# A change to a kernel

A Trainium2 kernel in raw Bass. Each change is traced through the code before it is run; then its result is given, and at the end why.

## The inputs

From the reference program:

~~~python
D_MODEL = 2048
BATCH = 1
SEQ = 256
DEPTH = 2
HEAD_DIM = 128
ATTN_WIDTH = D_MODEL // 2
N_Q_HEADS = ATTN_WIDTH // HEAD_DIM
N_KV_HEADS = max(1, N_Q_HEADS // 4)
GQA_GROUP = N_Q_HEADS // N_KV_HEADS
KV_WIDTH = N_KV_HEADS * HEAD_DIM
WINDOW = 128
BLOCK = 128
GMLP_WIDTH = D_MODEL - ATTN_WIDTH
GMLP_HEAD_DIM = 128
N_GMLP_HEADS = GMLP_WIDTH // GMLP_HEAD_DIM
CHUNK = 128
IN_WIDTH = ATTN_WIDTH + 2 * KV_WIDTH + 2 * GMLP_WIDTH
D_FF = 5632
CONV_WIDTH = 3
ROPE_THETA = 10000.0
EPS = 1e-6
MASK_VALUE = -1e30
DEPTH_2 = 1
CTX_LEN = 256
GRID_W = 64
N_MOD = 6
D_MIX = D_MODEL
HY_W = D_MIX // 2
HY_GROUPS = 8
HY_ORDER = 2
HY_PROJ = (HY_ORDER + 1) * HY_W
HY_CONV = 3
HY_POS_EMB = 33
HY_FILT_H = 64
HY_TARGET = 1e-2
HY_FAST = 0.3
HY_SLOW = 1.5
SSD_W = D_MIX - HY_W
SSD_HEADDIM = 64
SSD_HEADS = SSD_W // SSD_HEADDIM
SSD_GROUPS = 2
SSD_HPG = SSD_HEADS // SSD_GROUPS
SSD_STATE = 128
SSD_CONV = 3
SSD_CHUNK = 128
SSD_XBC = SSD_W + 2 * SSD_GROUPS * SSD_STATE
def setup_inputs(seed=0):
    out = dict(first_inputs(seed))
    for name, value in second_inputs(seed + 1).items():
        if name != "x":
            out[name + "_2"] = value
    return out
def setup_inputs(seed=0):
    import zlib
    import numpy as np
    out = dict(_drawn_inputs(seed))
    spreads = {}
    factors = {'norm1_g': 3.058,
     'q_norm_g': 8.0,
     'k_norm_g': 8.0,
     'sink': 8.0,
     'sgu_ln_g': 8.0,
     'sgu_ln_b': 8.0,
     'b_s': 7.067,
     'attn_out_g': 5.664,
     'sgu_out_g': 5.943,
     'norm2_g': 5.311,
     'conv_b': 8.0,
     'ctx_2': 6.403,
     'c_ctx_2': 8.0,
     'norm1_w_2': 11.172,
     'hy_conv_b_2': 37.171,
     'filt_freq_2': 2.672,
     'hy_norm_w_2': 56.856,
     'ssd_conv_b_2': 64.0,
     'ssd_d_2': 64.0,
     'ssd_norm_w_2': 56.0,
     'norm2_w_2': 11.215}
    for name, (base, spread) in spreads.items():
        noise = np.random.default_rng([zlib.crc32(name.encode()), seed]).standard_normal(out[name].shape)
        drawn = base * np.exp(spread * noise) if base else spread * noise
        out[name] = jnp.asarray(drawn.astype(out[name].dtype))
    for name, factor in factors.items():
        out[name] = (out[name] * factor).astype(out[name].dtype)
    return out
~~~

## The kernel

This version passes the check below. Parts that the changes do not touch are left out, as marked.

~~~python
import math
import numpy as np
D, TOK, TT, P = 2048, 256, 2, 128
KT = D // P
CH = 512
NS = 4
HD, NQ, NKV = 128, 8, 2
DFF = 5632
FT = DFF // P
NPAIR = DFF // CH
EPS = 1e-6
HYW = SSW = 1024
HY_EMB, HY_HID = 33, 64
NH, PH = 16, 64
# ... lines 15 to 46 left out
def program(nc, t, out):
# ... lines 48 to 54 left out
    def sb(name, shape, dtype=F32, at=None):
        size = 4 * int(np.prod(shape[1:]))
        if at is None:
            at = base[0]
            base[0] = at + (size + 31) // 32 * 32
        return nc.alloc_sbuf_tensor_at(name, shape, dtype, offset=at), at
    def sbt(name, shape, dtype=F32, at=None):
        return sb(name, shape, dtype, at)[0]
    x_sb = sbt("x_sb", [P, TT, D])
    raw, lo, hi, at_raw, at_hi = [], [], [], [], []
# ... lines 65 to 72 left out
    ident = sbt("ident_sb", [P, P])
# ... lines 74 to 98 left out
    scale2 = sbt("scale2", [P, 3, KT])
    c_parts, c_ss, c_rstd = sbt("c_parts", [P, TT, 4]), st("c_ss", TT), st("c_rstd", TT)
    dt_b = sbt("dt_b", [P, 32], at=at_band + 1280)
    a_log = sbt("a_log", [P, 32], at=at_band + 1408)
    d_res = sbt("d_res", [P, NH], at=at_band + 1792)
# ... lines 104 to 111 stand in the diff
        nonlocal a
        r = sbt(name, shape, dtype, a)
        a += 4 * int(np.prod(shape[1:]))
# ... lines 115 to 178 left out
    hc_h = sbt("hc_h", [P, KT, TOK], F32R, at(64))
    hc_f = sbt("hc_f", [P, KT, TOK], at=at(48))
    hc_l = sbt("hc_l", [P, KT, TOK], F32R, at(48))
# ... lines 182 to 208 left out
    FC = 256
# ... lines 210 to 220 left out
    g_rows = [sbt(f"g_rows{i}", [P, D], at=at(104)) for i in range(2)]
    g_diags = [sbt(f"g_diag{i}", [P, 4, P], at=(at_junk2, at_sum0)[i]) for i in range(2)]
    g_diag = g_diags[0]
    hid_h = sbt("hid_h", [P, KT, TOK], F32R, at(32))
    hid_l = sbt("hid_l", [P, KT, TOK], F32R, at(48))
    n2_f = sbt("n2_f", [P, KT, TOK], at=at(32))
    y2 = [sbt(f"y2_{i}", [P, TT, CH], at=at(88 + 4 * i)) for i in range(2)]
    res_t = [sbt(f"res_t{i}", [P, TT, CH], at=at(80 + 4 * i)) for i in range(2)]
    f_norm = sbt("f_norm", [P, D], at=at(64))
    y_sum = [sbt(f"y_sum{i}", [P, TT, CH], at=at((96, 100, 72, 76)[i])) for i in range(4)]
# ... lines 231 to 236 left out
    ps = lambda n: nc.alloc_psum_tensor(n, [P, CH], F32)
    acc = [[ps(f"acc{p}{i}") for i in range(TT)] for p in range(2)]
    tb = [ps(f"turn{i}") for i in range(2)]
    side = [ps("side0"), ps("side1")]
    sem = nc.alloc_semaphore
    w_loaded = [[sem(f"w_loaded{s}_{h}") for h in range(2)] for s in range(NS)]
    w_hi = [[sem(f"w_hi{s}_{h}") for h in range(2)] for s in range(NS)]
    w_lo = [[sem(f"w_lo{s}_{h}") for h in range(2)] for s in range(NS)]
    w_free = [[sem(f"w_free{s}_{h}") for h in range(2)] for s in range(NS)]
    acc_free = [sem(f"acc_free{p}") for p in range(2)]
    t_full = [sem(f"t_full{b}") for b in range(2)]
    t_free = [sem(f"t_free{b}") for b in range(2)]
# ... lines 249 to 252 left out
    ctx_n, gate_full, gate_rows = sem("ctx_n"), sem("gate_full"), sem("gate_rows")
# ... lines 254 to 262 left out
    ada_post, ada_mod = sem("ada_post"), sem("ada_mod")
# ... lines 264 to 274 left out
    side_full = [sem(f"side_full{b}") for b in range(2)]
    side_free = [sem(f"side_free{b}") for b in range(2)]
    gate2_s, ssd_sq, mix_s = sem("gate2_s"), sem("ssd_sq"), sem("mix_s")
# ... lines 278 to 284 stand in the diff
    O_END = [max(n for n in range(16) if O_SEQ[n][0] == c) for c in range(4)]
    O_ORDER = [["p0", "p1", "p2", "p3", "p4", "p5", "p6", "a0", "p7", "p8", "p9", "p10", "p11", "a1", "p12", "p13", "p14", "p15"]]
    O_ADA = {5: (0, 0), 6: (0, 1), 10: (1, 0), 11: (1, 1)}
    UP_ORDER = ["p0", "p1", "p2", "a0", "p3", "p4", "p5", "p6", "a1", "p7"]
    def spread(after, first):
        order = []
        for n in range(11):
            order.append(f"p{n}")
            if n in after:
                order.append(f"a{first + after.index(n)}")
# ... lines 295 to 303 left out
    ADA_LAYER, ADA_SINGLE, ADA_UP = 9, 2, 4
# ... lines 305 to 307 left out
    PRODUCT_AT, ADA_AT, UP_AT, at_ = {}, {}, [], 0
# ... lines 309 to 332 left out
    UL = U_UP + 4 * NPAIR
    assert UL % 2 == 0
    ACC, counts = {}, [1, 1]
    for l in range(2):
        uses_ = [(("in", c), c + l, 1) for c in range(7)] + [(("o", c), c + 1 + l, 1) for c in range(4)]
# ... lines 338 to 351 left out
        count, last = {"in": (4, 7), "o": (16, 1), "dn": (DN, 4)}[stage]
# ... lines 353 to 382 left out
    DT = 3
    SHARED = 4
    FIRST = [0, 4, 8, 12] + [13 + 5 * c for c in range(8)]
    OUT0 = FIRST[-1] + 5
    OUT = [(0, 2), (0, 3), (1, 2), (1, 3), (0, 0), (0, 1), (1, 0), (1, 1)] + [(c, k) for c in (2, 3) for k in range(4)]
    OUT_FIRST = [min(n for n in range(16) if OUT[n][0] == c) for c in range(4)]
    OUT_LAST = [max(n for n in range(16) if OUT[n][0] == c) for c in range(4)]
# ... lines 390 to 401 left out
    def mlp_product(n):
        return mlp_at(f"p{n}") if n < 32 else MLP_L + mlp_at(f"p{n - 32}")
# ... lines 404 to 411 left out
    def ring(n, q=0):
        return n % NS, q * (MLP_L // NS) + (R2 + n // NS)
# ... lines 414 to 425 left out
    for n in list(range(3)) + list(HY_CH):
        streams = "xc" if n < 3 else "x"
# ... lines 428 to 438 left out
    MLP_U = UL + 2 + len(order) // 2
# ... lines 440 to 448 left out
    for z, pairs in enumerate(Z_PAIRS):
        for m, p in enumerate(pairs):
            if p < 2:
                uses[p].append(("Z", z, m))
    for c in range(4):
        uses[c % 2].append(("out", c))
    USES = {u: (p, counts[p] + i) for p in range(2) for i, u in enumerate(uses[p])}
    MLP_A = [counts[p] + len(uses[p]) for p in range(2)]
# ... lines 457 to 461 left out
        side_uses[b] += [("conv", o, c) for o in range(2) for c in range(2)]
        side_uses[b] += (["root"], [])[b]
    SIDE = [{u: k for k, u in enumerate(side_uses[b])} for b in range(2)]
# ... lines 465 to 470 stand in the diff
    def dt_view(w, h):
        return w[:, 2 * h, 0:256].rearrange("p (k n) -> p k n", n=32)
    def conv_buffers(n, s):
# ... lines 474 to 478 left out
    def table_rows(l):
        r0, pairs = 0, []
        for name, n in (("norm1_g", 16), ("norm2_g", 16), ("attn_out_g", 8), ("sgu_out_g", 8)):
            pairs.append((staged[r0:r0 + n, 0], layer_rows(name, l, n)))
            r0 += n
        pairs.append((staged[r0:r0 + 8, 0], t["b_s"][ds(l, 1)].rearrange("o h p -> (o h) p")))
        pairs.append((staged[0:88, 1], layer_rows("conv_b", l, 88)))
# ... lines 486 to 491 left out
    def _(sp):
        def piece(src, s, r, n=4):
            for h in range(2):
                ks = slice(2 * h, min(2 * h + 2, n))
                sp.wait_ge(w_free[s][h], r)
# ... lines 497 to 500 left out
        sp.dma_start(ident[:], t["ident"]).then_inc(ident_in, 16)
# ... lines 502 to 591 left out
        def filter_load(s):
            o, ch = s // 4, slice(s % 4 * FC, (s % 4 + 1) * FC)
            sp.wait_ge(flt_taps, s)
            w3 = t["filt_w3_2"][0].rearrange("k (o d n) -> k o d n", o=2, d=2)
            sp.dma_start(flt_w[:], w3[:, o, :, ch]).then_inc(flt_in, 16)
            sp.dma_start(flt_decay[:], t["decay"][:, :, ch]).then_inc(flt_in, 16)
            sp.dma_start(flt_b[s % 2][:], t["hy_bias_2"][:, o, ch].to_broadcast([P, FC])).then_inc(flt_in, 16)
# ... lines 599 to 610 left out
        for j, (col, _, _) in enumerate(CHUNKS):
            if j == DT:
                s, r = ring(FIRST[j])
                for h in range(2):
                    sp.wait_ge(w_free[s][h], r)
# ... lines 616 to 632 left out
        for n in (2, 3):
            for h in range(2):
                sp.wait_ge(w_free[ring(OUT0 + n)[0]][h], ring(OUT0 + n)[1])
# ... lines 636 to 660 left out
        for i in range(TT):
            for c in range(4):
                sp.wait_ge(final_s, 4 * i + c + 1)
# ... lines 664 to 691 left out
    def _(act_):
        def split_hi(s, r, n=4):
            for h in range(2):
                ks = slice(2 * h, min(2 * h + 2, n))
                act_.wait_ge(w_loaded[s][h], r * 16)
                nc.scalar.activation(hi[s][:, ks], raw[s][:, ks], ACT.Copy).then_inc(w_hi[s][h], 1)
# ... lines 698 to 707 left out
        def layer_tables(l):
            act_.wait_ge(t_full[0], unit(l, U_TAB)[1])
            nc.scalar.activation(table[:, 0:T_CB], tb[0][:, 0:T_CB], ACT.Copy)
            nc.scalar.activation(table[:, T_CB:T_CW], tb[0][:, P:P + 88], ACT.Copy).then_inc(t_free[0], 1)
            act_.wait_ge(t_full[1], unit(l, U_TAB)[1])
            nc.scalar.activation(table[:, T_CW:].rearrange("p (k f) -> p k f", k=3),
                                 tb[1][:, 0:3 * P].rearrange("p (k f) -> p k f", k=3)[:, :, 0:88], ACT.Copy).then_inc(t_free[1], 1)
# ... lines 715 to 729 left out
        def whole_hi(names, full, dst, kt0):
            for i, u in enumerate(names):
                b, k = UNITS[u]
                act_.wait_ge(t_free[b], k + 1)
                two = slice(kt0 + 2 * i, kt0 + 2 * i + 2)
# ... lines 735 to 769 left out
        for l in range(2):
# ... lines 771 to 787 left out
            for c in range(7):
# ... lines 789 to 835 left out
                sl, r = product_place(l, "in", c, 3)
# ... lines 837 to 839 left out
                for i in range(TT):
# ... lines 841 to 844 left out
                    elif c < 3:
                        nc.scalar.activation(qk[:, i, 4 * c - 4:4 * c].rearrange("p h d -> p (h d)"), src[:], ACT.Copy, scale=root).then_inc(acc_free[p], 1)
                    else:
                        dst = gv if c < 5 else gu
                        o = CH * ((c - 3) % 2)
                        nc.scalar.activation(dst[:, i, o:o + CH], src[:], ACT.Gelu_apprx_tanh, scale=root).then_inc(acc_free[p], 1)
# ... lines 851 to 878 left out
            def gate_values(sl, r):
                act_.wait_ge(w_free[sl][1], r + 1)
                for k in range(TT):
                    nc.scalar.activation(y[1][:, k], acc[l][k][:], ACT.Copy, scale=x_rstd[:, k:k + 1]).then_inc(acc_free[l], 1)
            def up_pair(j, before, off, rb, i, q0, total):
# ... lines 884 to 886 left out
                def product_done(n):
                    sl, r = up_place(off, rb, f"p{n}")
                    act_.wait_ge(w_free[sl][1], r + 1)
# ... lines 890 to 901 left out
                for k in range(TT):
                    nc.scalar.activation(y[0][:, k], acc[1 - l][k][:], ACT.Copy, scale=x_rstd[:, k:k + 1]).then_inc(acc_free[1 - l], 1)
# ... lines 904 to 912 left out
            def act_hi(i):
                ks = slice(4 * DN_KT[i], 4 * DN_KT[i] + 4)
                nc.scalar.activation(ah[:, ks], act[:, ks], ACT.Copy).then_inc(ah_s, 1)
# ... lines 916 to 944 left out
        def split_hi2(n, q=0):
            s, r = ring(n, q)
            for h in range(2):
                act_.wait_ge(w_loaded[s][h], r * 16)
                v = (lambda w: dt_view(w, h)) if n == FIRST[DT] else lambda w: w[:, 2 * h:2 * h + 2]
                nc.scalar.activation(v(hi[s]), v(raw[s]), ACT.Copy).then_inc(w_hi[s][h], 1)
# ... lines 951 to 964 left out
        def back2(n, s):
            for i in range(back_units((n, s))):
# ... lines 967 to 970 left out
                else:
                    nc.scalar.activation(conv_dest(n, s, i), tb[b][:], ACT.Silu if n < 3 else ACT.Copy).then_inc(t_free[b], 1)
        split_hi2(2)
        act_.wait_ge(rstd, 18)
        nc.scalar.activation(x_n[:, 0], x_sb[:, 0], ACT.Copy, scale=x_rstd[:, 0:1]).then_inc(xn_ready, 1)
        split_hi2(3)
        whole_features([("x", i) for i in range(8)], in_f, in_h)
        for j in range(12):
            for n, s in pieces_of(j):
# ... lines 980 to 1001 left out
                if (j, s) == (SHARED + 1, 1):
                    act_.wait_ge(side_full[0], SIDE[0]["cum"] + 1)
                    nc.scalar.activation(dt_cum[:].rearrange("p t h -> p (t h)"), side[0][:, 0:P], ACT.Exp).then_inc(side_free[0], 1)
                if j == SHARED + 2 and s % 2 == 1:
                    for g in range(2):
                        act_.wait_ge(side_full[g], SIDE[g]["state", s // 2] + 1)
                        nc.scalar.activation(states[:, s // 2, g * CH:(g + 1) * CH], side[g][:], ACT.Copy).then_inc(side_free[g], 1)
            sl, r = ring(pieces_of(j)[-1][0])
            if j == DT:
                p, _ = USES["in", DT, "c"]
                act_.wait_ge(dt_ctx_s, 1)
                nc.scalar.activation(dt_T[:, 1], acc[p][0][0:32, 0:TOK], ACT.Copy).then_inc(acc_free[p], 1)
                p, _ = USES["in", DT, "x"]
                act_.wait_ge(w_free[sl][1], r + 1)
                nc.scalar.activation(dt_T[:, 0], acc[p][0][0:32, 0:TOK], ACT.Copy).then_inc(acc_free[p], 1)
                continue
            act_.wait_ge(w_free[sl][1], r + 1)
            for st_ in ("xc" if j < SHARED else "x"):
                p, k = USES["in", j, st_]
                for i in range(TT):
# ... lines 1022 to 1024 left out
                    else:
                        cols = 256 if (j, st_) == (2, "c") else CH
                        a = nc.scalar.activation(conv_buffers(j, st_)[0][:, i, 0:cols], acc[p][i][:, 0:cols], ACT.Copy)
                a.then_inc(acc_free[p], 1)
# ... lines 1029 to 1044 left out
        for i in range(4):
            b, k = UNITS["g", i]
            act_.wait_ge(t_full[b], k)
            nc.scalar.activation(g_rows[0][:, i * CH:(i + 1) * CH], tb[b][:], ACT.Copy).then_inc(t_free[b], 1)
# ... lines 1049 to 1070 left out
        def scaled_chunk(c):
            for u in (2 * c, 2 * c + 1):
                b, k = UNITS["n2", u]
                act_.wait_ge(t_full[b], k)
                for f in range(2):
                    kt = 2 * u + f
                    a = nc.scalar.activation(n2_f[:, kt], tb[b][:, f * TOK:(f + 1) * TOK], ACT.Copy, scale=scale2[:, 2, kt:kt + 1])
                a.then_inc(t_free[b], 1)
        for n in range(16):
            if n >= 2:
                split_hi2(OUT0 + n + 2)
            if n in OUT_LAST:
                x_squares2(OUT_LAST.index(n) + 1, OUT_LAST.index(n))
            if n - 3 in OUT_LAST:
                scaled_chunk(OUT_LAST.index(n - 3))
        scaled_chunk(3)
        for i in range(8):
            act_.wait_ge(n2_s, i + 1)
            for kt in (2 * i, 2 * i + 1):
                a = nc.scalar.activation(in_h[:, kt], n2_f[:, kt], ACT.Identity, bias=mod[:, 48 + kt, 0:1])
# ... lines 1091 to 1097 stand in the diff
                    for h in range(2):
                        act_.wait_ge(w_loaded[s][h], r * 16)
                        nc.scalar.activation(hi[s][:, 2 * h:2 * h + 2], raw[s][:, 2 * h:2 * h + 2], ACT.Copy).then_inc(w_hi[s][h], 1)
# ... lines 1101 to 1115 stand in the diff
                    act_.wait_ge(ada_mod, q + ADA_GATE)
                    for f in range(4):
                        kt = q * 4 + (4 * ADA_GATE + f)
                        a = nc.scalar.activation(g_diag[:, f], ident[:], ACT.Copy, scale=mod[:, ds(kt, 1), 0])
                    a.then_inc(gdiag_s, 1)
                if n == MLP_ROWS:
                    act_.wait_ge(gate_full, q + 1)
                    nc.scalar.activation(g_rows[1][:, ds(q * CH, CH)], side[1][:], ACT.Copy).then_inc(gate_rows, 1)
# ... lines 1124 to 1127 left out
    def _(dve):
        def split_lo(s, r, n=4):
            for h in range(2):
                ks = slice(2 * h, min(2 * h + 2, n))
                dve.wait_ge(w_hi[s][h], r)
                nc.vector.tensor_tensor(lo[s][:, ks], raw[s][:, ks], hi[s][:, ks].bitcast(F32), ALU.subtract).then_inc(w_lo[s][h], 1)
# ... lines 1134 to 1150 left out
        def modulate(i, both):
            dve.wait_ge(ada_post, i + 1)
            if both:
                nc.vector.tensor_tensor(mod[:, ds(i * 4, 4)], side[0][:, 0:8].rearrange("p (f c) -> p f c", c=2),
                                        b_ada[:, ds(i * 4, 4)].unsqueeze(2).to_broadcast([P, 4, 2]), ALU.add).then_inc(ada_mod, 1)
            else:
                nc.vector.tensor_tensor(mod[:, ds(i * 4, 4), 0], side[0][:, 0:4], b_ada[:, ds(i * 4, 4)], ALU.add).then_inc(ada_mod, 1)
        def add_to_x(l, stage, c, n):
            p, _ = ACC[l, stage, c]
            s, r = product_place(l, stage, 0 if stage == "o" else c, n)
            dve.wait_ge(w_free[s][1], r + 1)
            for i in range(TT):
                at = x_sb[:, i, ds(c * CH, CH)]
                nc.vector.tensor_tensor(at, at, acc[p][i][:], ALU.add).then_inc(acc_free[p], 1)
        nc.vector.memset(cond_rows[:], 0.0).then_inc(first_clear, 1)
        nc.vector.memset(staged[:], 0.0).then_inc(staged_clear, 1)
        for s in range(NS):
            for h in range(2):
                dve.sem_inc(w_free[s][h], 1)
# ... lines 1170 to 1174 left out
        def whole(names, full, low, high, which, shift, kt0, done):
            def low_part(i):
                dve.wait_ge(part2_hi, done + i + 1)
                two = slice(kt0 + 2 * i, kt0 + 2 * i + 2)
                nc.vector.tensor_tensor(low[:, two], full[:, two], high[:, two].bitcast(F32), ALU.subtract).then_inc(part2_lo, 1)
# ... lines 1180 to 1207 left out
        def ada_half(s, r, q, half, vectors):
# ... lines 1209 to 1219 left out
            dve.drain().then_inc(w_lo[s][half], 1)
            dve.sem_inc(w_free[s][half], 1)
# ... lines 1222 to 1246 left out
        for l in range(2):
# ... lines 1248 to 1251 left out
            def evicted(c):
                p, count = ACC[l, "in", c]
                dve.wait_ge(acc_free[p], count + 2)
# ... lines 1255 to 1412 left out
            for n in range(16):
# ... lines 1414 to 1423 left out
                if n in (2, 3):
                    k0 = 8 + 4 * (n - 2)
# ... lines 1426 to 1585 left out
        def filter_taps(s):
            for b in range(2):
                dve.wait_ge(side_full[b], SIDE[b]["h", s] + 1)
            two = lambda b: side[b][:].rearrange("p (t n) -> p t n", t=TT)
            nc.vector.tensor_tensor(flt_h0[:], two(0), flt_decay[:], ALU.mult).then_inc(side_free[0], 1)
            nc.vector.scalar_tensor_tensor(flt_q[:, 0], two(1)[:, 0], not_first[:], flt_decay[:, 0], ALU.mult, ALU.mult)
            nc.vector.tensor_tensor(flt_q[:, 1], two(1)[:, 1], flt_decay[:, 1], ALU.mult).then_inc(side_free[1], 1)
# ... lines 1593 to 1627 left out
        for i in range(8):
# ... lines 1629 to 1631 left out
            two = slice(2 * i, 2 * i + 2)
            nc.vector.tensor_tensor(in_l[:, two], in_f[:, two], in_h[:, two].bitcast(F32), ALU.subtract).then_inc(part2_lo, 1)
        dve.sem_inc(mt_used, 2)
        def last_modulation(i):
            dve.wait_ge(side_full[0], SIDE[0]["ada", i] + 1)
            nc.vector.tensor_tensor(mod[:, 4 * i:4 * i + 4, 0], side[0][:, 0:4], b_ada[:, 4 * i:4 * i + 4], ALU.add).then_inc(side_free[0], 1)
        for j in range(12):
            for n, s in pieces_of(j):
                if n + 2 in ADA2:
                    i, q = ADA2[n + 2]
                    sl, r = ring(n + 2)
                    for h in range(2):
                        dve.wait_ge(w_loaded[sl][h], r * 16)
                        c_sums(ada_last[i - ADA_BLOCK], raw[sl][:, 2 * h:2 * h + 2], 4 * q + 2 * h, 2).then_inc(w_hi[sl][h], 1)
                        dve.drain().then_inc(w_lo[sl][h], 1)
                        dve.sem_inc(w_free[sl][h], 1)
# ... lines 1648 to 1659 left out
                if j == DT:
                    sl, r = ring(FIRST[DT])
                    dve.wait_ge(w_free[sl][1], r + 1)
# ... lines 1663 to 1718 left out
        for g in range(2):
            for i in range(TT):
                ch = slice(g * CH, (g + 1) * CH)
# ... lines 1722 to 1731 left out
            a.then_inc(acc_free[g], 1)
        dve.drain()
        nc.vector.tensor_tensor(xs[0][:], xs[0][:], zg[:], ALU.mult).then_inc(gate2_s, 1)
        def spectra(z):
            o, c = z // 2, z % 2
            ch = slice(c * CH, (c + 1) * CH)
            for m in range(2):
# ... lines 1739 to 1749 left out
                if Z_PAIRS[z][m] < 2:
                    a.then_inc(acc_free[Z_PAIRS[z][m]], 1)
# ... lines 1752 to 1755 left out
        def convolved(z):
            o, c = z // 2, z % 2
            ch = slice(c * CH, (c + 1) * CH)
            for i in range(TT):
                dve.wait_ge(side_full[i], SIDE[i]["conv", o, c] + 1)
                nc.vector.tensor_tensor(hy[0][:, i, ch], side[i][:], hy[1 + o][:, i, ch], ALU.mult).then_inc(side_free[i], 1)
# ... lines 1762 to 1786 left out
        split_lo2(OUT0 + 2)
# ... lines 1788 to 1793 left out
        nc.vector.tensor_scalar(ss2[:, 1], ss2[:, 1], 1.0 / P, EPS, ALU.mult, ALU.add).then_inc(stat, 1)
        dve.wait_ge(rstd, 20)
        z_groups = hy[0][:].rearrange("p t (g w) -> p (t g) w", w=P)
# ... lines 1797 to 1807 stand in the diff
            if n >= 2:
                split_lo2(OUT0 + n + 2)
            if n in OUT_LAST:
# ... lines 1811 to 1817 stand in the diff
            dve.wait_ge(part2_hi, 24 + i + 1)
            for kt in (2 * i, 2 * i + 1):
                a = nc.vector.scalar_tensor_tensor(in_l[:, kt], n2_f[:, kt], mod[:, 48 + kt, 0:1], in_h[:, kt].bitcast(F32), ALU.add, ALU.subtract)
            a.then_inc(part2_lo, 1)
        for u in (6, 7):
            b, k = UNITS["n2", u]
            dve.wait_ge(t_free[b], k + 1)
        dve.wait_ge(side_full[0], SIDE[0]["root"] + 1)
        for i in range(8):
            two = n2_f[:, 2 * i:2 * i + 2]
            nc.vector.tensor_tensor(two, two, side[0][:, 0:TOK].unsqueeze(1).to_broadcast([P, 2, TOK]), ALU.mult).then_inc(n2_s, 1)
            if i > 0:
                block_n2_low(i - 1)
# ... lines 1831 to 1837 stand in the diff
                    for h in range(2):
                        ks = slice(2 * h, 2 * h + 2)
                        dve.wait_ge(w_hi[s][h], r)
                        nc.vector.tensor_tensor(lo[s][:, ks], raw[s][:, ks], hi[s][:, ks].bitcast(F32), ALU.subtract).then_inc(w_lo[s][h], 1)
                if n % NS == 1 and 1 <= n // NS <= 4:
                    c = n // NS - 1
# ... lines 1844 to 1865 stand in the diff
                if n == MLP_MOD:
                    dve.wait_ge(ada_post, q + (2 * ADA_LAYER + 1))
                    kt = q * 4 + 4 * ADA_GATE
                    nc.vector.tensor_tensor(mod[:, ds(kt, 4), 0], side[0][:, 0:4], b_ada[:, ds(kt, 4)], ALU.add).then_inc(ada_mod, 1)
                if last and n in (17, 21, 25, 28):
                    c = (n - 17) // 4 if n < 28 else 3
                    ch = slice(c * CH, (c + 1) * CH)
                    dve.wait_ge(gate_rows, c + 2)
                    nc.vector.tensor_tensor(y_sum[c][:], y_sum[c][:], g_rows[1][:, ch].unsqueeze(1).to_broadcast([P, TT, CH]), ALU.mult)
                    dve.drain()
                    nc.vector.tensor_tensor(x_sb[:, :, ch], x_sb[:, :, ch], y_sum[c][:], ALU.add)
                    dve.drain()
        for c in range(4):
            nc.vector.memset(y_sum[c][:], 0.0)
# ... lines 1880 to 1884 left out
        for i in range(TT):
            for c in range(4):
                ch = slice(c * CH, (c + 1) * CH)
                nc.vector.scalar_tensor_tensor(x_sb[:, i, ch], x_sb[:, i, ch], x_rstd[:, i:i + 1], f_norm[:, ch], ALU.mult, ALU.mult).then_inc(final_s, 1)
    @block.tensor
    def _(pe):
        def product(p, s, r, high, low, k0, first, final):
            for k in range(4):
                kt = k0 + k
                if k % 2 == 0:
                    pe.wait_ge(w_lo[s][k // 2], r)
# ... lines 1896 to 1900 left out
                if k % 2 == 1:
                    last.then_inc(w_free[s][k // 2], 1)
        def ada_total(i, both):
            pe.wait_ge(ada_mod, i + 1)
# ... lines 1905 to 1923 left out
        def turn2(u, blocks, to=None):
# ... lines 1925 to 1944 left out
        for b in range(2):
            nc.tensor.transpose(tb[b][:, 0:P], cond_rows[:, b], ident[:]).then_inc(t_full[b], 1)
# ... lines 1947 to 1951 left out
        for l in range(2):
# ... lines 1953 to 1987 left out
            def take_acc(stage, c):
                p, count = ACC[l, stage, c]
                pe.wait_ge(acc_free[p], count)
                return p
            def added(stage, c):
                p, count = ACC[l, stage, c]
                pe.wait_ge(acc_free[p], count + 2)
# ... lines 1995 to 2000 left out
            for c in range(7):
                p = take_acc("in", c)
                for s in range(NS):
# ... lines 2004 to 2009 left out
                    if (l, c, s) == (1, 0, 0):
                        pq, count = ACC[0, "dn", 3]
                        pe.wait_ge(acc_free[pq], count + 2)
# ... lines 2013 to 2070 left out
            def turn_chunk(j, c):
                pe.wait_ge(acc_free[(vp, gp)[c]], j * 2 + ((v_reads, g_reads)[c] + 2))
# ... lines 2073 to 2079 left out
            def up_pair(j, before, off, rb, i, q0, total):
                def up_product(n):
                    product((vp, gp)[n // 4], *up_place(off, rb, f"p{n}"), n2_high, n2_low, 4 * (n % 4), 0, KT - 1)
                pe.wait_ge(acc_free[vp], j * 2 + v_reads)
# ... lines 2084 to 2095 left out
                pe.wait_ge(acc_free[gp], j * 2 + g_reads)
# ... lines 2097 to 2101 left out
            for c in range(4):
                p = take_acc("dn", c)
                for i in range(DN):
# ... lines 2105 to 2130 left out
                    if (c, i) in DN_TOTAL:
                        total = l * ADA_LAYER + DN_TOTAL[c, i]
# ... lines 2133 to 2135 left out
                        for u in (2 * (i - 6), 2 * (i - 6) + 1):
                            turn2(("ctx", u), [ctx_sb[:, j, kt * P:(kt + 1) * P] for kt in (2 * u, 2 * u + 1) for j in range(TT)])
        def product2(n, k0, streams, q=0, first=0, final=KT - 1, frees=True):
            s, r = ring(n, q)
# ... lines 2140 to 2163 stand in the diff
                        nc.tensor.matmul(o, wl[:, k], h_[:, kt], start=False, stop=False)
                        last = nc.tensor.matmul(o, wh[:, k], l_[:, kt], start=False, stop=(kt == KT - 1))
                    if done is not None and h == 1:
                        last.then_inc(done, 1)
                last.then_inc(w_free[s][h], 1)
        def turn_dt():
            for s in "xc":
                read(("in", DT, s))
            o = fill_side(1, "dt")
            for m in range(2):
                for i in range(TT):
                    at_ = 32 * (2 * m + i)
                    last = nc.tensor.transpose(o[:, at_:at_ + 32], dt_T[:, m, i * P:(i + 1) * P], ident[0:32, 0:32])
            last.then_inc(side_full[1], 1)
        def take(use):
            p, k = USES[use]
            pe.wait_ge(acc_free[p], k)
            return p
        def read(use):
            p, k = USES[use]
            pe.wait_ge(acc_free[p], k + 1)
        def emptied(u):
            b, k = UNITS[u]
            pe.wait_ge(t_free[b], k + 1)
# ... lines 2188 to 2210 left out
        def running_sums():
            o = fill_side(0, "cum")
            pe.wait_ge(da_s, 1)
            for m in range(2):
                near = ((LE, GE), (GT, LT))[m]
                for i in range(TT):
                    for d in range(2):
                        at_ = 64 * m + 32 * i + NH * d
# ... lines 2219 to 2231 left out
        def last_total(i):
            sl, r = ring(max(n for n in ADA2 if ADA2[n][0] == i))
            o = fill_side(0, ("ada", i))
            pe.wait_ge(w_free[sl][1], r + 1)
# ... lines 2236 to 2238 left out
        def filter_visit(slot):
            if slot in FLT_A:
                s = FLT_A.index(slot)
                if s == 0:
                    pe.wait_ge(ada_mod, 2 * ADA_LAYER + 1)
# ... lines 2244 to 2258 left out
                    for tt in range(TT):
                        last = nc.tensor.matmul(o[:, tt * FC:(tt + 1) * FC], fdft[:, m, tt], src[:, tt], start=True, stop=True)
                    last.then_inc(side_full[m], 1)
# ... lines 2262 to 2270 stand in the diff
                    product2(n, 4 * s, streams[1:], frees=False)
                    filter_visit(s - 4)
                    if s > 0:
                        turn_x2(2 * s - 2)
                        turn_x2(2 * s - 1)
            for n, s in pieces_of(j):
# ... lines 2277 to 2280 left out
                if j == DT:
                    product_dt(n, [(*streams[1][0:3], dt_ctx_s), (*streams[0][0:3], None)])
                    filter_visit(n)
                    continue
                product2(n, 4 * s, streams[0:1] if j == 0 else streams)
# ... lines 2286 to 2312 left out
        def head_sums(h, m):
            pe.wait_ge(dlh_s, h + 1)
            for d in range(2):
# ... lines 2316 to 2318 left out
                own = ((0, 0), (2 * P, P)) if d == 0 else ((P, 0), (2 * P, 2 * P))
# ... lines 2320 to 2322 left out
                part = 2 * P if d == 0 else P
# ... lines 2324 to 2404 left out
        def turn_added(c):
            pe.wait_ge(x_up, c + 1)
            for u in (2 * c, 2 * c + 1):
                turn2(("n2", u), [x_sb[:, j, kt * P:(kt + 1) * P] for kt in (2 * u, 2 * u + 1) for j in range(TT)])
        for n, (c, k) in enumerate(OUT):
            if n == 0:
                for i in (2, 3):
                    emptied(("ssd", i))
            if n in (NS, NS + 1):
                for i in (2 * (n - NS), 2 * (n - NS) + 1):
# ... lines 2415 to 2421 stand in the diff
                turn_added(OUT_LAST.index(n - 2))
        turn_added(3)
        o = fill_side(0, "root")
        pe.wait_ge(diag_s, 1)
        for i in range(TT):
# ... lines 2427 to 2463 stand in the diff
                            last = nc.tensor.matmul(side[0][:, f:f + 1], ada_sum[0][:, f * P:(f + 1) * P], one[:], start=True, stop=True)
                        last.then_inc(ada_post, 1)
                    if n == MLP_SPREAD:
                        pe.wait_ge(gate_rows, q + 1)
                        pe.wait_ge(gdiag_s, q + 5)
# ... lines 2469 to 2474 stand in the diff
    block_guard.__exit__(None, None, None)
def kernel(**inputs):
    import concourse.bacc as bacc
# ... lines 2478 to 2489 left out
~~~

## The check

Each version is built for the chip and then run in the instruction-level simulator with its race detector on. The run must end, and the outputs must be finite and agree with the reference within bounds. A version can fail by a data race, a semaphore race, a deadlock, NaN or inf, wrong values, a read of memory that it has not written, or a refusal by the build. The simulator fills memory that was never written with NaN and refuses most reads of bytes that still belong to an earlier tile.

## Change 1, to the kernel above

~~~diff
--- before.py
+++ after.py
@@ -104,8 +104,8 @@
     filt = sbt("filt", [HY_HID, 3])
     not_first = st("not_first_sb", 1)
     ss2, rstd2 = sbt("ss2", [P, 2, 16]), sbt("rstd2", [P, 2, 16])
-    in_h, U = sb("in_h", [P, KT, TOK], F32R)
-    in_l = sbt("in_l", [P, KT, TOK], F32R)
+    in_hl, U = sb("in_hl", [P, 2, KT, TOK], F32R)
+    in_h, in_l = in_hl[:, 0], in_hl[:, 1]
     KB = 1024
     a = U + 8 * KB
     def ar(name, shape, dtype=F32):
@@ -278,7 +278,8 @@
     sin_arg, sin_s, spec_s = sem("sin_arg"), sem("sin_s"), sem("spec_s")
     yf_s, conv_s, gdiag_s = sem("yf_s"), sem("conv_s"), sem("gdiag_s")
     n2_s = sem("n2_s")
-    hid_hi, hid_sq, final_s = sem("hid_hi"), sem("hid_sq"), sem("final_s")
+    hid_hi, hid_sq, hid_lo, final_s = sem("hid_hi"), sem("hid_sq"), sem("hid_lo"), sem("final_s")
+    hid_free, sum_free = [sem(f"hid_free{b}") for b in range(2)], [sem(f"sum_free{b}") for b in range(3)]
     IN_ORDER = [["p0", "p1", "p2", "p3"]] * 7
     O_SEQ = [(0, 0), (0, 1), (1, 0), (1, 1), (0, 2), (0, 3), (1, 2), (1, 3)] + [(c, k) for c in (2, 3) for k in range(4)]
     O_BEGIN = [min(n for n in range(16) if O_SEQ[n][0] == c) for c in range(4)]
@@ -465,6 +466,8 @@
     def z_banks(z, m):
         p = Z_PAIRS[z][m]
         return acc[p] if p < 2 else [tb[UNITS["z", z, i][0]] for i in range(TT)]
+    hid_banks = [[*acc[0], *acc[1]], [*tb, *side]]
+    sum_banks, SUM_AT = [tb, acc[0], acc[1]], [1, 2, 1, 0]
     w_in_b, w_out_b = t["w_in_2"][0], t["w_out_2"][0]
     w1_b, w2_b = t["w_mlp1_2"][0], t["w_mlp2_2"][0]
     V_N1, V_N2, V_HY, V_SSD, V_CB, V_CW = 0, 16, 32, 40, 48, 84
@@ -1091,7 +1094,6 @@
             a.then_inc(part2_hi, 1)
         def hidden(q, last):
             kq = q * 4 if last else act_.snap(q * 4)
-            xq = None if last else 0
             for n in range(32):
                 if not (last and n >= 30):
                     s, r = ring(mlp_product(n + 2), q)
@@ -1101,15 +1103,9 @@
                 if n % NS == 1 and 1 <= n // NS <= 4:
                     c = n // NS - 1
                     for u in range(2):
-                        act_.wait_ge(t_full[u], kq + (MLP_U + c))
-                        nc.scalar.activation(hid_h[:, 4 * c + 2 * u:4 * c + 2 * u + 2].rearrange("p k n -> p (k n)"), tb[u][:], ACT.Copy).then_inc(hid_hi, 1)
-                if n < 16 and n % NS == 3:
-                    p = n // NS % 2
-                    sl, r = ring(mlp_product(n), q)
-                    act_.wait_ge(w_free[sl][1], r + 1)
-                    for i in range(TT):
-                        a = nc.scalar.activation(y2[p][:, i], acc[p][i][:], ACT.Relu)
-                    a.then_inc(acc_free[p], 1)
+                        if u == 0:
+                            act_.wait_ge(hid_sq, kq + (c + 1))
+                        nc.scalar.activation(hid_h[:, 4 * c + 2 * u:4 * c + 2 * u + 2].rearrange("p k n -> p (k n)"), y2[c % 2][:, u], ACT.Copy).then_inc(hid_hi, 1)
                 if last and n >= 16 and n % NS == 3:
                     x_squares2(4 + (n - 16) // NS + 1, (n - 16) // NS)
                 if n == MLP_DIAG:
@@ -1797,11 +1793,11 @@
         nc.vector.tensor_tensor(z_groups, z_groups, rstd2[:, 1].unsqueeze(2).to_broadcast([P, 16, P]), ALU.mult).then_inc(mix_s, 1)
         split_lo2(OUT0 + 3)
         mix_low(1)
-        def gated_add(g, p, c):
+        def gated_add(g, p, c, banks, free):
             ch = slice(c * CH, (c + 1) * CH)
             for i in range(TT):
-                a = nc.vector.tensor_tensor(res_t[p][:, i], acc[p][i][:], g_rows[g][:, ch], ALU.mult)
-            a.then_inc(acc_free[p], 1)
+                a = nc.vector.tensor_tensor(res_t[p][:, i], banks[i][:], g_rows[g][:, ch], ALU.mult)
+            a.then_inc(free, 1)
             dve.drain()
             nc.vector.tensor_tensor(x_sb[:, :, ch], x_sb[:, :, ch], res_t[p][:], ALU.add).then_inc(x_up, 1)
         for n in range(16):
@@ -1811,7 +1807,7 @@
                 sl, r = ring(OUT0 + n)
                 dve.wait_ge(w_free[sl][1], r + 1)
                 c = OUT_LAST.index(n)
-                gated_add(0, c % 2, c)
+                gated_add(0, c % 2, c, acc[c % 2], acc_free[c % 2])
         x_norm(56, 21)
         diagonal(x_rstd)
         def block_n2_low(i):
@@ -1831,7 +1827,6 @@
         block_n2_low(7)
         def hidden(q, last):
             hq = 8 * q if last else dve.snap(q * 8)
-            aq = 4 * q if last else dve.snap(q * 4)
             for n in range(32):
                 if not (last and n >= 30):
                     s, r = ring(mlp_product(n + 2), q)
@@ -1844,22 +1839,31 @@
                     for u in range(2):
                         dve.wait_ge(hid_hi, hq + (2 * c + u + 1))
                         two = slice(4 * c + 2 * u, 4 * c + 2 * u + 2)
-                        nc.vector.tensor_tensor(hid_l[:, two].rearrange("p k n -> p (k n)"), tb[u][:],
-                                                hid_h[:, two].rearrange("p k n -> p (k n)").bitcast(F32), ALU.subtract).then_inc(t_free[u], 1)
+                        nc.vector.tensor_tensor(hid_l[:, two].rearrange("p k n -> p (k n)"), y2[c % 2][:, u],
+                                                hid_h[:, two].rearrange("p k n -> p (k n)").bitcast(F32), ALU.subtract).then_inc(hid_lo, 1)
                 if n % NS == 3:
                     c, p = n // NS % 4, n // NS % 2
+                    sl, r = ring(mlp_product(n), q)
+                    dve.wait_ge(w_free[sl][1], r + 1)
                     if n >= 16:
-                        sl, r = ring(mlp_product(n), q)
-                        dve.wait_ge(w_free[sl][1], r + 1)
+                        banks, free = sum_banks[SUM_AT[c]], sum_free[SUM_AT[c]]
                         if last:
-                            gated_add(1, p, c)
+                            gated_add(1, p, c, banks, free)
                         else:
                             for i in range(TT):
-                                a = nc.vector.tensor_tensor(y_sum[c][:, i], y_sum[c][:, i], acc[p][i][:], ALU.add)
-                            a.then_inc(acc_free[p], 1)
+                                a = nc.vector.tensor_tensor(y_sum[c][:, i], y_sum[c][:, i], banks[i][:], ALU.add)
+                            a.then_inc(free, 1)
                     else:
-                        dve.wait_ge(acc_free[p], aq + (MLP_A[p] + c // 2 + 1))
-                        nc.vector.tensor_tensor(y2[p][:], y2[p][:], y2[p][:], ALU.mult).then_inc(hid_sq, 1)
+                        for f in range(4):
+                            bank = hid_banks[p][f]
+                            nc.vector.tensor_copy(y2[p][:, f // 2, f % 2 * TOK:(f % 2 + 1) * TOK], bank[:, TOK:])
+                        dve.drain()
+                        for f in range(4):
+                            part = y2[p][:, f // 2, f % 2 * TOK:(f % 2 + 1) * TOK]
+                            a = nc.vector.tensor_tensor(part, part, hid_banks[p][f][:, 0:TOK], ALU.add)
+                        a.then_inc(hid_free[p], 1)
+                        dve.drain()
+                        nc.vector.scalar_tensor_tensor(y2[p][:], y2[p][:], 0.0, y2[p][:], ALU.max, ALU.mult).then_inc(hid_sq, 1)
                 if n in MLP_ADA:
                     k, h = MLP_ADA[n]
                     ada_half(*ring(mlp_at(f"a{k}"), q), k, h, 1)
@@ -2140,24 +2144,42 @@
             for h in range(2):
                 pe.wait_ge(w_lo[s][h], r)
                 wh, wl = hi[s][:, 2 * h:2 * h + 2], lo[s][:, 2 * h:2 * h + 2]
-                for p, h_, l_, cols in streams:
+                for banks, h_, l_, cols in streams:
                     for k in range(2):
                         kt = k0 + 2 * h + k
                         for i in range(TT):
                             tok = slice(i * P, (i + 1) * P)
-                            o = acc[p][i][:, 0:cols]
+                            o = banks[i][:, 0:cols]
                             nc.tensor.matmul(o, h_[:, kt, tok], wh[:, k, 0:cols], start=(kt == first), stop=False)
                             nc.tensor.matmul(o, h_[:, kt, tok], wl[:, k, 0:cols], start=False, stop=False)
                             last = nc.tensor.matmul(o, l_[:, kt, tok], wh[:, k, 0:cols], start=False, stop=(kt == final))
                 if frees:
+                    last.then_inc(w_free[s][h], 1)
+        def product_features(n, k0, banks, q):
+            s, r = ring(n, q)
+            for k in range(4):
+                kt, h = k0 + k, k // 2
+                if k % 2 == 0:
+                    pe.wait_ge(w_lo[s][h], r)
+                for f in range(4):
+                    cols = slice(f * P, (f + 1) * P)
+                    both = banks[f][:].rearrange("p (a n) -> p a n", a=2)
+                    own = banks[f][:, 0:TOK]
+                    if kt < KT - 1:
+                        nc.tensor.matmul(both, hi[s][:, k, cols], in_hl[:, :, kt], start=(kt == 0), stop=False)
+                        last = nc.tensor.matmul(own, lo[s][:, k, cols], in_hl[:, 0, kt], start=False, stop=False)
+                    else:
+                        nc.tensor.matmul(own, lo[s][:, k, cols], in_hl[:, 0, kt], start=False, stop=False)
+                        last = nc.tensor.matmul(both, hi[s][:, k, cols], in_hl[:, :, kt], start=False, stop=True)
+                if k % 2 == 1:
                     last.then_inc(w_free[s][h], 1)
         def product_dt(n, streams):
             s, r = ring(n)
             for h in range(2):
                 pe.wait_ge(w_lo[s][h], r)
                 wh, wl = dt_view(hi[s], h), dt_view(lo[s], h)
-                for p, h_, l_, done in streams:
-                    o = acc[p][0][0:32, 0:TOK]
+                for banks, h_, l_, done in streams:
+                    o = banks[0][0:32, 0:TOK]
                     for k in range(KT // 2):
                         kt = KT // 2 * h + k
                         nc.tensor.matmul(o, wh[:, k], h_[:, kt], start=(kt == 0), stop=False)
@@ -2262,9 +2284,9 @@
         pe.wait_ge(dft_in, 48)
         for j in range(12):
             cols = CHUNKS[j][2]
-            streams = [(take(("in", j, "x")), in_h, in_l, 32 if j == DT else CH)]
+            streams = [(acc[take(("in", j, "x"))], in_h, in_l, 32 if j == DT else CH)]
             if j < SHARED:
-                streams.append((take(("in", j, "c")), hc_h, hc_l, cols))
+                streams.append((acc[take(("in", j, "c"))], hc_h, hc_l, cols))
             if j == 0:
                 for n, s in pieces_of(j):
                     pe.wait_ge(part2_lo, 2 * s + 2)
@@ -2415,7 +2437,7 @@
                     emptied(("hy", i))
             if n in OUT_FIRST:
                 p = take(("out", c))
-            product2(OUT0 + n, 4 * k, [(c % 2, in_h, in_l, CH)], 0, 4 * OUT[OUT_FIRST[c]][1], 4 * OUT[OUT_LAST[c]][1] + 3)
+            product2(OUT0 + n, 4 * k, [(acc[c % 2], in_h, in_l, CH)], 0, 4 * OUT[OUT_FIRST[c]][1], 4 * OUT[OUT_LAST[c]][1] + 3)
             if n in (1, 2):
                 turn_branch(1, (2 * n - 2, 2 * n - 1))
             if n - 2 in OUT_LAST:
@@ -2427,37 +2449,32 @@
             last = nc.tensor.matmul(o[:, i * P:(i + 1) * P], masks[:, ONES], diag[:, i], start=True, stop=True)
         last.then_inc(side_full[0], 1)
         def hidden(q, last_q):
-            aq = 4 * q if last_q else pe.snap(q * 4)
-            def turn_hidden(c):
-                p = c % 2
-                pe.wait_ge(hid_sq, aq + (c + 1))
-                for u in range(2):
-                    pe.wait_ge(t_free[u], aq + (MLP_U + c))
-                    for f in range(2 * u, 2 * u + 2):
-                        for i in range(TT):
-                            at_ = (f % 2) * TOK + i * P
-                            last = nc.tensor.transpose(tb[u][:, at_:at_ + P], y2[p][:, i, f * P:(f + 1) * P], ident[:])
-                    last.then_inc(t_full[u], 1)
+            hq = 8 * q if last_q else pe.snap(q * 8)
+            def twice(k):
+                return 2 * q + k if last_q else pe.snap(q * 2 + k)
             for c in range(4):
-                p = c % 2
-                pe.wait_ge(acc_free[p], aq + (MLP_A[p] + c // 2))
+                pe.wait_ge(hid_free[c % 2], twice(c // 2))
+                if c == 0:
+                    pe.wait_ge(sum_free[1], twice(0))
+                    pe.wait_ge(sum_free[2], q)
+                if c == 1:
+                    pe.wait_ge(sum_free[0], q)
+                    pe.wait_ge(ada_mod, q + (2 * ADA_LAYER + 1))
+                    pe.wait_ge(gate_rows, q + 1)
                 for s in range(NS):
                     if c == 0:
                         pe.wait_ge(part2_lo, 16 + 2 * s + 2)
-                    product2(mlp_product(NS * c + s), 4 * s, [(p, in_h, in_l, CH)], q)
-                    if s == 0 and c > 0:
-                        turn_hidden(c - 1)
+                    product_features(mlp_product(NS * c + s), 4 * s, hid_banks[c % 2], q)
             for c in range(4):
-                p = c % 2
-                pe.wait_ge(acc_free[p], aq + (MLP_A[p] + 2 + c // 2))
+                if c < 2:
+                    pe.wait_ge(hid_free[c], twice(2))
+                if c == 2:
+                    pe.wait_ge(sum_free[1], twice(1))
                 for s in range(NS):
                     if c == 0:
-                        for u in range(2):
-                            pe.wait_ge(t_free[u], aq + (MLP_U + s + 1))
+                        pe.wait_ge(hid_lo, hq + 2 * (s + 1))
                     n = 16 + NS * c + s
-                    product2(mlp_product(n), 4 * s, [(p, hid_h, hid_l, CH)], q)
-                    if (c, s) == (0, 0):
-                        turn_hidden(3)
+                    product2(mlp_product(n), 4 * s, [(sum_banks[SUM_AT[c]], hid_h, hid_l, CH)], q)
                     if n == MLP_TOTAL:
                         pe.wait_ge(ada_sums, q + (2 * ADA_LAYER + 1))
                         for f in range(4):
@@ -2469,6 +2486,10 @@
                         for f in range(4):
                             last = nc.tensor.matmul(side[1][:, f * P:(f + 1) * P], masks[:, ONES], g_diag[:, f], start=True, stop=True)
                         last.then_inc(gate_full, 1)
+        for p in range(2):
+            pe.wait_ge(acc_free[p], MLP_A[p])
+        for u in (6, 7):
+            emptied(("n2", u))
         with pe.Fori(0, 3) as q:
             hidden(q, False)
         hidden(3, True)
~~~

### Trace

1. The diff, in order.
- `in_h` and `in_l` become halves of one tensor `in_hl` [P, 2, 16, 256] at U.
- New semaphores: `hid_lo`, `hid_free[0..1]`, `sum_free[0..2]`.
- `hid_banks`: set 0 is the four acc banks, set 1 is tb0, tb1, side0, side1. `sum_banks` with `SUM_AT = [1, 2, 1, 0]` gives acc[0], acc[1], acc[0], tb.
- ACT `hidden`: the Relu eviction goes. `hid_h` is copied from `y2` after `hid_sq`.
- `gated_add` takes banks and a semaphore; the OUT caller passes the old ones.
- DVE `hidden`: `hid_l` from `y2` with `hid_lo`; it now evicts the hidden product, adds the halves and squares.
- PE: `product2` and `product_dt` take bank lists; `product_features` is new; `turn_hidden` goes; new waits in `hidden` and before the loop.

2. Layout of `in_hl`. Each half was 4·16·256 = 16384 bytes, already a multiple of 32, so `in_l` stood at U + 16384. The joined tensor is 32768 bytes from U, with its second half at U + 16384. Neither U nor the following base moves. The printed uses `in_h[:, kt]` and `in_l[:, two]` index an access pattern just as well.

3. Operands of `product_features`. Stationary `hi[s][:, k, cols]` is [128 inputs, 128 features]. Moving `in_hl[:, :, kt]` is [128, 2, 256], 512 columns, with partitions in dim 0. Output `both` is [128, 2, 256], one full 2 KiB bank. `own` is 256 columns. The weight-stationary orientation is the one `product_dt` already uses. Nothing exceeds the 512-column bank limit.

4. Do the flags accumulate correctly? At kt=0 `both` has start=True over the whole bank and sets all its columns; `own` follows with start=False and adds. For kt 1 to 14 both add. At kt=15 `own` goes first and `both` stops. Each of the four banks has one group, so no second start clears bits, as the Trainium skill's PSUM page warns can happen. Result: columns 0:256 hold hi·x_h + lo·x_h, columns 256:512 hold hi·x_l. These are the same three terms as before.

5. Weight slots. `wait_ge(w_lo[s][h], r)` occurs at k=0 and k=2; `w_free[s][h]` is incremented at k=1 and k=3 on the f=3 matmul. That is one increment per half per product, as in `product2`. Matmuls finish in order, so the k=3 increment covers all four banks.

6. DVE eviction, n=3 (c=0, p=0). It waits `w_free[sl][1] >= r+1`, so PE is done. Four copies of `bank[:, TOK:]` fill `y2[0]`; drain; four adds with `bank[:, 0:TOK]`, each with one PSUM input; the last increments `hid_free[0]`; drain; then (y2 max 0)·y2, which is relu squared. Both same-engine read-after-write pairs have a drain between them. f=0,1 land in `[:, 0]` and f=2,3 in `[:, 1]`, so `y2[:, u]` is features 2u, 2u+1 by token, matching `hid_h[:, 4c+2u : 4c+2u+2]`.

7. The high and low parts. ACT at n=5, u=0 waits `hid_sq >= 4q+1`, given at DVE n=3. It copies and gives `hid_hi` twice. DVE n=5 waits `8q+1` and `8q+2`, writes `hid_l` and gives `hid_lo`. The last trip is n=17, c=3, `hid_sq >= 4q+4` from n=15. `y2[0]` is next overwritten at DVE n=11; ACT's read of it was acknowledged by `hid_hi` at n=5. For `y2[1]` the pair is n=9 and n=15. Across q, `y2[0]` from c=2 is read at n=13 and rewritten at n=3 of the next q.

8. Can `hid_h` be overwritten while the previous q's PE products read it? ACT's write at n=5 follows `hid_sq`, which follows DVE's wait on PE product 3 of this q, which is behind all earlier matmuls. The same chain protects `hid_l`. At q=0 it also protects the overlaid `n2_f`, whose last readers precede `part2_lo`.

9. First use of the banks at q=0. Before the loop PE waits `acc_free[p] >= MLP_A[p]` for both p, which covers the OUT reads, and `emptied(("n2", 6))`, `(7)` for tb0 and tb1. side[0] held "root": DVE reads it before `block_n2_low(7)`, and PE waits `part2_lo >= 24` at c=0, s=3, before c=1 writes side[0]. side[1] was last read by DVE in `convolved`, among the printed uses, earlier in the same DVE order.

10. Steady counts. `hid_free[p]` rises 2 per q, `sum_free[1]` 2, `sum_free[0]` and `sum_free[2]` 1.
- Hidden c=0: `sum_free[1] >= 2q`, `sum_free[2] >= q`: previous sums read.
- Hidden c=1: `sum_free[0] >= q` for tb; `ada_mod >= q+19` and `gate_rows >= q+1` for side[0] and side[1] of the previous q.
- Hidden c=2, 3: `hid_free >= 2q+1`, from DVE n=3, 7.
- Sum c=0: `hid_free[0] >= 2q+2`, from DVE n=11, frees acc[0] and acc[1], so sum c=1 into acc[1] is covered.
- Sum c=1: `hid_free[1] >= 2q+2`, from n=15, covers tb for sum c=3.
- Sum c=2: `sum_free[1] >= 2q+1`, from n=19.
With q=3 they are 6, 3, 7, 8 and 7, all reached.

11. Does the ada total touch side[0] before DVE read the hidden bank there? side[0] is part of set 1, last read at DVE n=15. `if n == MLP_TOTAL` runs after its product. From n=19 on it is safe: s=3 waits `hid_lo >= 8q+8`, given at DVE n=17. For n of 16 to 18 only `hid_lo` 2, 4 or 6 would be held and the write would race. The value of `MLP_TOTAL` is in left-out lines. The explicit `hid_free[1]` wait at sum c=1 is placed as if totals start at n >= 20; no printed line contradicts it. The same holds for `MLP_SPREAD` on side[1].

12. Is there a cycle? DVE at n first makes lo n+2, then may wait on PE n. PE n needs lo n only, made at DVE n-2. ACT n=5 makes hi 7 before waiting `hid_sq`, so DVE n=5 gets hi 7. PE 19 waits DVE 17, which waits ACT 17, which waits DVE 15, which waits PE 15; all earlier. PE 8 waits DVE 3, PE 24 waits DVE 19, PE 20 waits DVE 15. `ada_mod` and `gate_rows` at c=1 name increments of the previous q. No cycle.

13. Removed waits. PE's `t_free`, `acc_free` and `hid_sq` waits in `hidden` go with the increments on the same semaphores. `t_full` is no longer given there, and its ACT wait is gone. Whether a left-out SP line waits on one of these is not shown. `gated_add` in the last q uses `banks` and `free` matching `SUM_AT`.

14. Small build matters. Six more semaphores, with the total not shown. `twice` makes a few short-lived snaps. `product2` callers printed all pass bank lists, and `product_dt` gets `streams[..][0:3]` whose first element is now a bank list, indexed `banks[0]`.

15. Weighing. No printed line yields a fault. The riskiest new access is PE's hidden product into tb and side at c=1, closed by `sum_free[0]`, `ada_mod` and `gate_rows`. Its counterpart, the ada total into side[0], is closed by `hid_free[c], twice(2)` if it falls at n >= 20, or by `hid_lo` at n=19. The remaining doubt is in unseen constants. The forecast is a pass.

Verdict before the run: it passes the check (chance of passing: 82 in 100).

### Result

The version passed the check. It also gave the right result on a Trainium2 chip.

## Why change 1 passed

A near version read memory that it had not written, or went out of bounds:

~~~text
RuntimeError: Attempt to read data for sbuf tensor in_hl_106 (id: 63) accessed memory that's potentially conflicting with
  - in_h_104 (line 60, 
~~~

From that version to this one (the hunks that bear on the fault; 4 others are left out):

~~~diff
--- before.py
+++ after.py
@@ -105,7 +105,6 @@
     not_first = st("not_first_sb", 1)
     ss2, rstd2 = sbt("ss2", [P, 2, 16]), sbt("rstd2", [P, 2, 16])
-    in_h, U = sb("in_h", [P, KT, TOK], F32R)
-    in_l = sbt("in_l", [P, KT, TOK], F32R)
-    in_hl = sbt("in_hl", [P, 2, KT, TOK], F32R, U)
+    in_hl, U = sb("in_hl", [P, 2, KT, TOK], F32R)
+    in_h, in_l = in_hl[:, 0], in_hl[:, 1]
     KB = 1024
     a = U + 8 * KB
~~~

The place most easily broken is the joint read `in_hl[:, :, kt]` in `product_features`: one matmul streams high and low halves that ACT and DVE wrote earlier as `in_h` and `in_l`. In the passing version `in_h, in_l = in_hl[:, 0], in_hl[:, 1]` makes every such write a write to `in_hl`, so the name read is the name written.

The near version had the same bytes but three tensors: `in_h`, `in_l`, and `in_hl` placed over them at `U`. Its message says a read of `in_hl_106` touched memory potentially conflicting with `in_h_104`. The message does not name the instruction; it is likely the first `both` matmul, as all writes had gone through the other names. The deciding rule, that bytes still belong to the tensor that wrote them, comes from the checker's description and the message, not from a skill page.

The bank reuse holds too: set 1 waits for `sum_free[0]`, `ada_mod` and `gate_rows`, set 0 for `sum_free[1]` and `sum_free[2]`, and the hidden results are released by `hid_free`. The near version's 4 other differing hunks are not printed; what they would do alone is not run.

The trace in hindsight. The forecast was right. Steps 4, 6 and 10 carry the arithmetic and bank reuse. Step 2 proved equal addresses, which the near version also had, and did not close ownership by name.

Step 11, "only `hid_lo` 2, 4 or 6 would be held", is false: the total also waits for `ada_sums` at q+19. For n=18 "the write would race" is false as well: product 18 waits for `w_lo` made at DVE n=16, after DVE read the banks at n=15. Step 12, "needs lo n only", is false: PE 8 also needs `hid_free[0]` at 2q+1, as the step itself later lists. Step 13, "go with the increments on the same semaphores", is false for `hid_sq`: DVE still increments it and ACT now waits.

Step 11 guessed at `MLP_TOTAL` and `MLP_SPREAD`, and steps 13 and 14 left SP waits and the semaphore total open; the pass settles these for the check, and the chip's result was right too.

To carry over. When a change reads two buffers through one joint operand, check that the earlier writes go through views of that same tensor; for most reads, equal addresses under another tensor name do not satisfy this checker.
